# A change to a kernel

A Trainium2 kernel in Tile. Each change is traced through the code before it is run; then its result is given, and at the end why.

## The inputs

From the reference program:

~~~python
D_MODEL = 1024
BATCH = 1
SEQ = 1024
DEPTH = 1
HEAD_DIM = 64
CONV_CH = 256
CONV_WIDTH = 31
N_Q_HEADS = 12
N_KV_HEADS = 4
Q_PER_KV = N_Q_HEADS // N_KV_HEADS
NSA_WIDTH = N_Q_HEADS * HEAD_DIM
MIX_WIDTH = CONV_CH + NSA_WIDTH
KV_WIDTH = N_KV_HEADS * HEAD_DIM
CMP_LEN = 32
CMP_STRIDE = 16
CMP_HIDDEN = 256
SEL_BLOCK = 64
SEL_TOPK = 8
WINDOW = 512
Q_BLOCK = 64
N_BRANCH = 3
FORCED_BONUS = 1000.0
D_FF = -(-8 * D_MODEL // (3 * 256)) * 256
IN_COLS = 2 * CONV_CH + NSA_WIDTH + 6 * KV_WIDTH + N_BRANCH * N_Q_HEADS
EPS = 1e-6
kernel_name = "hymba_conformer_nsa_alibi_trunk"
_drawn_inputs = setup_inputs
def setup_inputs(seed: int = 0) -> dict:
    key = jax.random.key(seed)
    ks = jax.random.split(key, 20)
    f32 = jnp.float32
    def nrm(k, shape, scale):
        return jax.random.normal(k, shape, f32) * scale
    return {
        "x": nrm(ks[0], (BATCH, SEQ, D_MODEL), 1.0),
        "attn_norm": 1.0 + nrm(ks[1], (DEPTH, D_MODEL), 0.05),
        "w_in": nrm(ks[2], (DEPTH, D_MODEL, IN_COLS), D_MODEL ** -0.5),
        "conv_w": nrm(ks[3], (DEPTH, CONV_WIDTH, CONV_CH), CONV_WIDTH ** -0.5),
        "conv_b": nrm(ks[4], (DEPTH, CONV_CH), 0.01),
        "conv_ln_g": 1.0 + nrm(ks[5], (DEPTH, CONV_CH), 0.05),
        "conv_ln_b": nrm(ks[6], (DEPTH, CONV_CH), 0.01),
        "cmp_k_pe": nrm(ks[7], (DEPTH, CMP_LEN, HEAD_DIM), 0.1),
        "cmp_k_w1": nrm(ks[8], (DEPTH, CMP_LEN, HEAD_DIM, CMP_HIDDEN), (CMP_LEN * HEAD_DIM) ** -0.5),
        "cmp_k_w2": nrm(ks[9], (DEPTH, CMP_HIDDEN, HEAD_DIM), CMP_HIDDEN ** -0.5),
        "cmp_v_pe": nrm(ks[10], (DEPTH, CMP_LEN, HEAD_DIM), 0.1),
        "cmp_v_w1": nrm(ks[11], (DEPTH, CMP_LEN, HEAD_DIM, CMP_HIDDEN), (CMP_LEN * HEAD_DIM) ** -0.5),
        "cmp_v_w2": nrm(ks[12], (DEPTH, CMP_HIDDEN, HEAD_DIM), CMP_HIDDEN ** -0.5),
        "w_out": nrm(ks[13], (DEPTH, MIX_WIDTH, D_MODEL), MIX_WIDTH ** -0.5),
        "ffn_norm": 1.0 + nrm(ks[14], (DEPTH, D_MODEL), 0.05),
        "w_gate_up": nrm(ks[15], (DEPTH, D_MODEL, 2 * D_FF), D_MODEL ** -0.5),
        "w_down": nrm(ks[16], (DEPTH, D_FF, D_MODEL), D_FF ** -0.5),
        "final_norm": 1.0 + nrm(ks[17], (D_MODEL,), 0.05),
    }
def setup_inputs(seed=0):
    import zlib
    import numpy as np
    out = dict(_drawn_inputs(seed))
    spreads = {}
    factors = {'conv_b': 8.0,
     'conv_ln_g': 2.922,
     'conv_ln_b': 21.595,
     'cmp_k_pe': 38.743,
     'cmp_v_pe': 2.899}
    for name, (base, spread) in spreads.items():
        noise = np.random.default_rng([zlib.crc32(name.encode()), seed]).standard_normal(out[name].shape)
        drawn = base * np.exp(spread * noise) if base else spread * noise
        out[name] = jnp.asarray(drawn.astype(out[name].dtype))
    for name, factor in factors.items():
        out[name] = (out[name] * factor).astype(out[name].dtype)
    return out
~~~

## The kernel

This version passes the check below. Parts that the changes do not touch are left out, as marked.

~~~python
import itertools
import math
from contextlib import ExitStack, contextmanager
import numpy as np
import concourse.bass as bass
import concourse.tile as tile
from concourse import mybir
from concourse.masks import make_identity
from concourse._compat import with_exitstack
F32 = mybir.dt.float32
F32R = mybir.dt.float32r
AF = mybir.ActivationFunctionType
# ... lines 13 to 15 left out
P = 128
T = 1024
DM = 1024
NT = T // P
KT = DM // P
CONV = 256
WIDTH = 31
HEADS = 12
GROUPS = 4
REP = HEADS // GROUPS
HD = 64
DFF = 2816
NF = DFF // P
# ... lines 29 to 43 left out
WCH = 1096
# ... lines 45 to 62 left out
MIXLAT = 6.0
# ... lines 64 to 67 left out
ACCS = "zs"
# ... lines 69 to 76 left out
def tile_hymba(ctx: ExitStack, tc, x, attn_norm, w_in, conv_w, conv_b, conv_ln_g, conv_ln_b,
# ... lines 78 to 80 left out
    dve, act, pool, pe, sp = nc.vector, nc.scalar, nc.gpsimd, nc.tensor, nc.sync
# ... lines 82 to 84 left out
    cp = ctx.enter_context(tc.tile_pool(name="const", bufs=1, side="left"))
    wp = ctx.enter_context(tc.tile_pool(name="weights", bufs=3, side="left"))
# ... lines 87 to 91 left out
    q_d = tc.dram_tile([2, HEADS * HD, T], F32, name="q_d")
# ... lines 93 to 96 left out
    mix_d = tc.dram_tile([2, DM, T], F32, name="mix_d")
# ... lines 98 to 111 left out
    kc = cp.tile([P, GROUPS, 2, 64], F32R, name="kc")
# ... lines 113 to 115 left out
    def run(gen):
        for _ in gen:
            pass
# ... lines 119 to 122 left out
    class Drive:
        def __init__(self):
            self.t, self.sides = 0.0, []
        def side(self, gen, at=0.0):
# ... lines 127 to 134 left out
        def run(self, main):
            for d in main:
                self.t += d
                for s in list(self.sides):
                    if s[0] <= self.t:
                        self.step(s)
# ... lines 141 to 160 left out
    class Feed:
        def __init__(self, loads, depth=3):
            self.loads, self.out, self.n, self.depth = loads, [], 0, depth
        def ahead(self, upto):
            while len(self.out) < min(upto, len(self.loads)):
                self.out.append(self.loads[len(self.out)]())
        def get(self, held=0):
            self.n += 1
            self.ahead(self.n - held + self.depth - 1)
            return self.out[self.n - 1]
    turn = [0, ACCS]
# ... lines 172 to 175 left out
    def load_w(parts, a, b, eng=pool):
        raw = wp.tile([P, WCH], F32, tag="raw", name="w_raw", bufs=2)
        hi = wp.tile([P, WCH], F32R, tag="whi", name="w_hi")
        lo = wp.tile([P, WCH], F32R, tag="wlo", name="w_lo")
# ... lines 180 to 184 left out
        for c, src in parts:
# ... lines 186 to 193 left out
    def split(hi, lo, src):
        pair = act.copy(hi, src), dve.tensor_sub(lo, src, hi.bitcast(F32))
        lastlo[0] = pair[1]
        return pair
    def norm_rows(dst, src, grow, p, tmp, aside=False):
        ss = p.tile([P, 1], F32, tag="ss", name="ss", bufs=4)
        act.activation(tmp, src, AF.Square, accum_out=ss)
# ... lines 201 to 203 left out
        if aside:
            act.mul(dst, src, rs)
            pool.tensor_mul(dst, dst, grow)
        else:
            dve.scalar_tensor_tensor(dst, src, rs, grow, op0=ALU.mult, op1=ALU.mult)
        return rs
    def transpose_tile(src, hhi, hlo, col, tag="t"):
        for jj in range(2):
            b = bank("tp", tag)
            for k in range(4):
                pe.transpose(b[:, k * P:(k + 1) * P], src[:, (jj * 4 + k) * P:(jj * 4 + k + 1) * P], ident)
            b3 = b.rearrange("p (k t) -> p k t", k=4)
            done = split(hhi[jj][:, :, col:col + P], hlo[jj][:, :, col:col + P], b3)
        return done
    py_stack, py = open_pool("conv", "left")
    pm_stack, pm = open_pool("pm", "left")
    p1_stack, p1 = open_pool("p1", "left")
# ... lines 221 to 224 left out
    def t3(shape, dt, name, bufs=3):
        return p1.tile(shape, dt, tag=name, name=name, bufs=bufs)
    def quarters(h, w):
        if h:
            return [pm.tile([P, 4, 512], F32R, tag=("act", "x1")[w], name="h1", bufs=2) for _ in range(2)]
        return [pa.tile([P, 4, 512], F32R, name=f"h0_{w}_{j}") for j in range(2)]
# ... lines 231 to 238 left out
    def value_tile(ws, g0, dst, t, behind=False):
        hf = t // 4
# ... lines 241 to 244 left out
        if behind:
            order.sort(key=lambda kc: (kc[0] // 4, kc[1] == 1, kc[1], kc[0]))
        for k, c in order:
            wh, wl = ws[k // 4]
            a, b = ((hhi, wh), (hhi, wl), (hlo, wh))[c]
            mm(o[:, :274], a[hf][k // 4][:, k % 4, tt], b[:, k % 4, :], start=n == 0, stop=n == 3 * KT - 1)
            n += 1
            yield 0.117
        vv = p1.tile([P, GROUPS, 2, HD], F32R, tag="vv", name="vv", bufs=2)
        split(vv[:, :, 0, :], vv[:, :, 1, :], o[:, :256].rearrange("p (g d) -> p g d", g=GROUPS))
        dve.tensor_copy(gates[:, t, g0:g0 + 18], o[:, 256:274])
        sp.dma_start(dst[t * P:(t + 1) * P, :, :], vv.bitcast(F32).rearrange("p g s d -> p g (s d)"))
    def value_gates(g0, hf):
        gt = gates[:, hf * 4:hf * 4 + 4, g0:g0 + 18]
# ... lines 259 to 261 left out
    def values(feed, g0, dst, hf):
        ws = [feed.get(), feed.get(1)]
        for t in range(hf * 4, hf * 4 + 4):
            yield from value_tile(ws, g0, dst, t)
        value_gates(g0, hf)
    xts, head = [], []
    def x_load(t):
        if t in (4, 5):
            xts.append(p2.tile([P, DM], F32, tag="xt", name="xt", bufs=2))
        else:
            if t % 2 == 0:
                pair[:] = [pa.tile([P, 2, DM], F32, tag="xc", name="xt", bufs=2)]
            xts.append(pair[0][:, t % 2, :])
        sp.dma_start(xts[t], x[0, t * P:(t + 1) * P, :])
# ... lines 276 to 287 left out
    turn[1] = ACCS3
    g1 = pa.tile([1, DM], F32, name="g1")
    sp.dma_start(g1, attn_norm)
# ... lines 291 to 294 left out
    gain = [bank("gb", "s") for _ in range(2)]
# ... lines 296 to 298 left out
    with tc.issue_after(scaled.ins):
        head.append(first_w[0]())
    x_load(1)
    head.append(first_w[1]())
# ... lines 303 to 306 left out
    first = Feed([lambda c=c: win_chunk(c) for ct in range(2) for c in (CONV + ct * P, ct * P)])
    first.ahead(2)
    for t in range(4):
# ... lines 310 to 314 left out
        run(value_tile(head, 0, vs_d, t, t == 0))
# ... lines 316 to 324 left out
    turn[1] = ACCS
# ... lines 326 to 332 left out
    sp.dma_start(rows[0:62, :], conv_w[0].rearrange("w (a c) -> (w a) c", a=2))
    sp.dma_start(rows[62:64, :], conv_b[0].rearrange("(a c) -> a c", a=2))
    sp.dma_start(rows[64:66, :], conv_ln_g[0].rearrange("(a c) -> a c", a=2))
    sp.dma_start(rows[66:68, :], conv_ln_b[0].rearrange("(a c) -> a c", a=2))
    sp.dma_start(rows[68:84, :], cmp_k_pe[0].rearrange("(j l) d -> j (l d)", l=2))
    sp.dma_start(rows[84:100, :], cmp_v_pe[0].rearrange("(j l) d -> j (l d)", l=2))
    rt = bank("rt", "t")
    pe.transpose(rt[:, :P], rows, ident)
    cols = py.tile([P, P], F32, name="cols")
# ... lines 342 to 344 left out
    cb = p1.tile([P, NT, 64], F32, name="cb")
    ft = p1.tile([P, NT, 16], F32, name="ft")
# ... lines 347 to 354 left out
    def more_tables(late, gap):
# ... lines 356 to 371 left out
        sp.dma_start(hot_d, hot[0:16, :])
# ... lines 373 to 385 left out
    def gemm_t(o, wh, wl, hf):
        n = 0
        for k in range(KT):
            for a, b in ((wh, hhi), (wl, hhi), (wh, hlo)):
                mm(o, a[:, k, :], b[hf][k // 4][:, k % 4, :], start=n == 0, stop=n == 3 * KT - 1)
                n += 1
                yield MM
    def project_d(feed, dst, row, halves, scaled=False):
        wh, wl = feed.get()
        for hf in halves:
            o = acc_bank("zo")
            yield from gemm_t(o, wh, wl, hf)
            zh = p1.tile([P, 512], F32R, tag="zh", name="zh", bufs=2)
            zl = p1.tile([P, 512], F32R, tag="zl", name="zl", bufs=2)
            if scaled:
                sc = qsc[:, row // P:row // P + 1]
                act.mul(zh, o, sc)
                lastlo[0] = dve.scalar_tensor_tensor(zl, o, sc, zh.bitcast(F32), op0=ALU.mult, op1=ALU.subtract)
            else:
                split(zh, zl, o)
            for i, z in ((0, zh), (1, zl)):
                sp.dma_start(dst[i, row:row + P, hf * 512:(hf + 1) * 512], z.bitcast(F32))
    def compress_in(feed, pe_col, out):
        ws = [feed.get(), feed.get(1)]
        xh = pa.tile([P, 8, GROUPS, 68], F32R, tag="xc", name="xh", bufs=2)
        xl = pa.tile([P, 8, GROUPS, 68], F32R, tag="xc", name="xl", bufs=2)
# ... lines 412 to 415 left out
        for hf in range(2):
            for m in range(2):
                wh, wl = ws[m]
                o = acc_bank("zc")
                yield from gemm_t(o, wh, wl, hf)
                for g2 in range(2):
                    for l2 in range(2):
                        src = o[g2 * 64:(g2 + 1) * 64, :].rearrange("p (c j l) -> p j c l", j=8, l=2)[:, :, :, l2]
                        sl = slice(l2 * 64, (l2 + 1) * 64)
                        dh = xh[sl, :, m * 2 + g2, hf * 32:hf * 32 + 32]
                        dl = xl[sl, :, m * 2 + g2, hf * 32:hf * 32 + 32]
                        split(dh, dl, src)
# ... lines 428 to 431 left out
    def compress(xh, xl, feed, w2, tag, out):
        hs = [bank("h0", tag), bank("h1", tag)]
        n = 0
        for jc in range(4):
            wh, wl = feed.get()
            if jc == 1:
                w2r = pa.tile([P, 2, HD], F32, tag="w2r", name="w2r")
# ... lines 439 to 449 left out
        for ht in range(2):
            bc = pa.tile([P, 1], F32, tag="bc", name="bc", bufs=2)
            dve.tensor_scalar(bc, hs[ht][:, 64:65], 0.5, None, op0=ALU.mult)
            af, th = [pa.tile([P, 256], F32, tag="af", name="af", bufs=2) for _ in range(2)]
            dve.tensor_scalar(af.rearrange("p (g n) -> p g n", g=GROUPS),
                              hs[ht][:, :264].rearrange("p (g n) -> p g n", g=GROUPS)[:, :, 0:64],
                              0.5, bc, op0=ALU.mult, op1=ALU.add)
            silu(af, th)
            split(ah[:, ht, :], al[:, ht, :], af)
        sp.dma_start(w2r, w2[0].rearrange("(t p) d -> p t d", p=P))
        w2h = pa.tile([P, 2, P], F32R, tag="w2h", name="w2h")
        w2l = pa.tile([P, 2, P], F32R, tag="w2l", name="w2l")
        for c in range(2):
            split(w2h[:, :, c * HD:(c + 1) * HD], w2l[:, :, c * HD:(c + 1) * HD], w2r)
        out.extend((ah, al, w2h, w2l))
    def compress_k(ah, al, w2h, w2l):
        o = bank("kc", "o")
# ... lines 467 to 471 left out
        split(kc[:, :, 0, :], kc[:, :, 1, :], o[:, :256].rearrange("p (g n) -> p g n", g=GROUPS))
    def compress_v(ah, al, w2h, w2l):
        o = bank("vc", "o")
        dup = pa.tile([P, 2, 2, GROUPS, 2, 64], F32R, tag="xc", name="dup", bufs=2)
        dh, dl = dup[:, 0], dup[:, 1]
        for c in range(2):
            for d, a in ((dh, ah), (dl, al)):
                dve.tensor_copy(d[:, :, :, c, :], a.bitcast(F32).rearrange("p t (g n) -> p t g n", g=GROUPS))
        for g in range(GROUPS):
            n = 0
            for ht in range(2):
                for a, b in ((dh, w2h), (dh, w2l), (dl, w2h)):
                    pe.matmul(o[:, g * HD:(g + 1) * HD], a[:, ht, g, :, :], b[:, ht, 0:HD],
                              start=n == 0, stop=n == 5)
                    n += 1
        o3 = o[:, :256].rearrange("p (g d) -> p g d", g=GROUPS)
        split(vcs[:, :, 0, :], vcs[:, :, 1, :], o3)
    tail = py.tile([P, 2, 30], F32, name="tail")
# ... lines 490 to 510 stand in the diff
        accs = [py.tile([P, 512], F32, tag="cacc", name="cacc", bufs=2) for _ in range(2)]
        for ct in range(2):
            ac = accs[ct]
            dve.tensor_scalar(ac, y[:, ct, 0:512], cols[:, ct:ct + 1], cols[:, 62 + ct:63 + ct], op0=ALU.mult,
                              op1=ALU.add)
            yield 0.0
            for w0 in range(1, WIDTH, 2):
                c2 = cols[:, 2 * w0 + ct:2 * w0 + ct + 3]
                if pace:
                    c2 = py.tile([P, 3], F32, tag="c2", name="c2", bufs=4)
                    pool.tensor_copy(c2, pace[-1])
                    pool.tensor_copy(c2, cols[:, 2 * w0 + ct:2 * w0 + ct + 3])
                for w in range(w0, w0 + 2):
                    c = 2 * (w - w0)
                    dve.scalar_tensor_tensor(ac, y[:, ct, w:w + 512], c2[:, c:c + 1], ac, op0=ALU.mult, op1=ALU.add)
                yield 0.0
        for _ in range(3):
            yield 0.0
        conv_accs[hf] = accs
    conv_accs = {}
    def conv_tail(hf):
        accs = conv_accs[hf]
        for q4 in range(4):
            t = hf * 4 + q4
            b = bank("cl", "t")
            for ct in range(2):
                pe.transpose(b[:, ct * P:(ct + 1) * P], accs[ct][:, q4 * P:(q4 + 1) * P], ident)
            st = py.tile([P, 6], F32, tag="st", name="st", bufs=2)
            dve.bn_stats(st, b[:, :256])
            mv = py.tile([P, 2], F32, tag="mv", name="mv", bufs=2)
            dve.bn_aggr(mv, st)
            rs = py.tile([P, 1], F32, tag="crs", name="crs", bufs=2)
            dve.tensor_scalar(rs, mv[:, 1:2], EPS, None, op0=ALU.add)
            pool.tensor_tensor(rs, rs, mhalf, op=ALU.pow)
            cn = py.tile([P, 256], F32, tag="cn", name="cn", bufs=2)
            dve.tensor_scalar(cn, b[:, :256], mv[:, 0:1], rs, op0=ALU.subtract, op1=ALU.mult)
            for _ in range(2):
# ... lines 548 to 550 left out
            for ct in range(2):
                pe.transpose(b[:, ct * P:(ct + 1) * P], cn[:, ct * P:(ct + 1) * P], ident)
            cf, th = [py.tile([P, 2, P], F32, tag="cn", name="cf", bufs=2) for _ in range(2)]
            for ct in range(2):
                dve.tensor_scalar(cf[:, ct, :], b[:, ct * P:(ct + 1) * P], cols[:, 64 + ct:65 + ct],
                                  cols[:, 66 + ct:67 + ct], op0=ALU.mult, op1=ALU.add)
            silu(cf, th)
            m2 = [py.tile([P, 2, P], F32R, tag=f"m{i}", name="m2") for i in range(2)]
            split(m2[0], m2[1], cf)
            for i in range(2):
                sp.dma_start(mix_d[i, 0:256, t * P:(t + 1) * P].rearrange("(c p) t -> p c t", p=P), m2[i].bitcast(F32))
            yield 0.0
        done.add(("conv", hf))
    done = set()
    def cmp_stage(g, qt):
        i0 = qt * 2
        qc = t3([P, REP, 256], F32R, "qc", 1)
        for w in range(2):
            sp.dma_start(qc[w * 64:(w + 1) * 64].bitcast(F32),
                         q_d[w, g * 192:(g + 1) * 192, i0 * P:(i0 + 2) * P].rearrange("(r d) t -> d r t", d=HD))
        s = t3([P, 6, 64], F32, "cs", 2)
        s4 = s.rearrange("p (i r) n -> p i r n", r=REP)
        yield 0.0
        for il in range(2):
            sb = bank("sc", "s")
            for r in range(REP):
                pe.matmul(sb[:, r * P:(r + 1) * P], qc[:, r, il * P:(il + 1) * P], kc[:, g], start=True, stop=True)
            sb4 = sb[:, :384].rearrange("p (r c n) -> p r c n", r=REP, c=2)
            dve.tensor_tensor(s4[:, il], sb4[:, :, 0, :], cb[:, i0 + il, :].unsqueeze(1).to_broadcast([P, REP, 64]),
# ... lines 580 to 582 left out
        m = p1.tile([P, 6], F32, tag="cm", name="cm", bufs=3)
        dve.tensor_reduce(m, s, axis=AX.X, op=ALU.min)
        dve.tensor_scalar(m, m, CLAMP, None, op0=ALU.min)
        bm = p1.tile([P, 6], F32, tag="bm", name="bm", bufs=3)
        dve.tensor_tensor(bm.rearrange("p (i r) -> p i r", r=REP), m.rearrange("p (i r) -> p i r", r=REP),
                          slo[:, g * REP:(g + 1) * REP].unsqueeze(1).to_broadcast([P, 2, REP]), op=ALU.mult)
        l = p1.tile([P, 6], F32, tag="cl", name="cl", bufs=3)
        for u in range(6):
            act.activation(s[:, u, :], s[:, u, :], AF.Exp, scale=-SLOPES[g * REP + u % REP], bias=bm[:, u:u + 1],
# ... lines 592 to 597 left out
        pool.tensor_tensor(pg.rearrange("p (i r) n -> p i r n", r=REP), s4,
                           gt.unsqueeze(3).to_broadcast([P, 2, REP, 64]), op=ALU.mult)
# ... lines 600 to 606 left out
        for e in range(2):
            src = pt3[e * 64:(e + 1) * 64]
            act.copy(pct[0:64, :, e, :], src)
            dve.tensor_sub(pct[64:128, :, e, :], src, pct[0:64, :, e, :].bitcast(F32))
        sp.dma_start(pc_d[g, qt], pct.bitcast(F32).rearrange("p v e q -> p (v e q)"))
        done.add(("pc", g, qt))
        if qt < 2:
            return
        im = p1.tile([P, 2, 64], F32, tag="im", name="im", bufs=2)
        pool.tensor_tensor(im, s4[:, :, 0, :], s4[:, :, 1, :], op=ALU.add)
        pool.tensor_tensor(im, im, s4[:, :, 2, :], op=ALU.add)
        ib = p1.tile([P, 2, 16], F32, tag="ib", name="ib", bufs=2)
# ... lines 619 to 622 left out
        us = p1.tile([P, 2, 16], F32, tag="us", name="us", bufs=4)
        for il in range(2):
            mx = p1.tile([P, 8], F32, tag="mx", name="mx", bufs=2)
# ... lines 626 to 628 left out
        chosen[g].append(us)
        if qt == 3:
# ... lines 631 to 634 left out
            bt = p1.tile([16, 512], F32, tag="bt", name="bt")
            yield 0.43
            dve.tensor_scalar(bt, ut[0:16, :], BIG, None, op0=ALU.mult)
            sp.dma_start(bias_d[g], bt)
            done.add(("bias", g))
    chosen = [[] for _ in range(GROUPS)]
    def attention(p, bufs, extra, ratio):
        parts = ((0, 1, 2, 3), (4, 5, 6, 7))
        steps = [(part, g, i, br) for part in range(2) for g in range(GROUPS) for i in parts[part] for br in (1, 0)]
# ... lines 644 to 647 left out
        def load_pair(g, i):
            q2 = p.tile([P, REP, 2 * P], F32R, tag="q", name="q2", bufs=bufs["q"])
            for w in range(2):
                sp.dma_start(q2[w * 64:(w + 1) * 64].bitcast(F32),
                             q_d[w, g * 192:(g + 1) * 192, i * P:(i + 2) * P].rearrange("(r d) t -> d r t", d=HD))
            for j in range(2):
                q2s[g, i + j] = [[q2[:, r, j * P:(j + 1) * P]] * 2 for r in range(REP)]
        def load(st):
            part, g, i, br = st
            hf = i // 4
            ns = parts[part][-1] + 1
            if i == parts[part][0]:
                assert not hf or (("kv", g // 2) in done and ("v", g // 2) in done)
                src = (ks_d, kw_d)[br]
                kk = p.tile([P, 2, T], F32R, tag=f"k{br}", name="kt", bufs=bufs["k"])[:, :, :ns * P]
                kf = kk.bitcast(F32)
                sl = src[:, g * 64:(g + 1) * 64, :ns * P].rearrange("w d t -> d w t")
                sp.dma_start(kf[0:64], sl)
                if br == 1 or not hf:
                    sp.dma_start(kf[64:128], sl)
                else:
                    sp.dma_start(kf[64:128, 0, :], sl[:, 0, :])
                    sp.dma_start(kf[64:80, 1, :], hot_d)
                kt[part, g, br] = kk
                vv = p.tile([P, NT, P], F32R, tag=f"v{br}", name="vt", bufs=bufs["v"])[:, :ns, :]
                sp.dma_start(vv.bitcast(F32), (vs_d, vw_d)[br][:ns * P, g, :].rearrange("(k p) d -> p k d", p=P))
                vt[part, g, br] = vv
            if br == 1 and not hf:
# ... lines 676 to 679 left out
                elif i == 3 and g + 1 < GROUPS:
                    load_pair(g + 1, 0)
            elif br == 1:
                cols_i = slice(i * P, (i + 1) * P)
                q2 = p.tile([P, 2, REP, P], F32R, tag="q", name="q2", bufs=bufs["q"])
                qf = q2.bitcast(F32)
                qs = [q_d[w, g * 192:(g + 1) * 192, cols_i].rearrange("(r d) t -> d r t", d=HD) for w in range(2)]
                sp.dma_start(qf[0:64, 0], qs[0])
                sp.dma_start(qf[64:128, 0], qs[1])
                sp.dma_start(qf[0:64, 1], qs[0])
                assert ("bias", g) in done
                il = i - 4
                sp.dma_start(qf[64:80, 1], bias_d[g, :, il * P:(il + 1) * P].unsqueeze(1).to_broadcast([16, REP, P]))
                q2s[g, i] = [[q2[:, w, r, :] for w in range(2)] for r in range(REP)]
        def load_pct(st):
            part, g, i, br = st
            assert ("pc", g, i // 2) in done
            pct = p.tile([P, REP * P], F32R, tag="pct2", name="pct", bufs=2)
            sp.dma_start(pct.bitcast(F32), pc_d[g, i // 2, :, (i % 2) * REP * P:(i % 2 + 1) * REP * P])
            pcts[g, i] = pct
        def scores(st, r):
            part, g, i, br = st
            hf = i // 4
# ... lines 703 to 709 left out
            if r == 0:
                prs[st] = [p.tile([P, REP], F32, tag="l3", name="l3", bufs=26)]
            l3 = prs[st][0]
            q2, kk_ = q2s[g, i][r], kt[part, g, br]
            if hf:
# ... lines 715 to 721 left out
            for a, e in zip(edges, edges[1:]):
# ... lines 723 to 726 left out
                if br == 0 and hf:
# ... lines 728 to 733 left out
                dve.tensor_tensor_reduce(pr[:, a:e], sv, base[:, t0:t0 + e - a], SLOPES[g * REP + r], m,
# ... lines 735 to 737 left out
            prs[st].append(pr)
            if r == REP - 1:
                pace.append(l3)
                dve.tensor_scalar(l3, l3, 1e-30, None, op0=ALU.max)
                dve.reciprocal(l3, l3)
                for r2 in range(REP):
# ... lines 744 to 747 left out
        def transposed(st, kk):
            pt = bank("pt", "t")
            for r in range(REP):
                pe.transpose(pt[:, r * P:(r + 1) * P], prs[st][1 + r][:, kk * P:(kk + 1) * P], ident)
            ph = p.tile([P, REP * P], F32R, tag="ph", name="ph", bufs=bufs["ph"])
            pl = p.tile([P, REP * P], F32R, tag="pl", name="pl", bufs=bufs["ph"])
            split(ph, pl, pt[:, :384])
            return ph, pl
        def product(st, kk, ph, pl):
            part, g, i, br = st
            nk = size(st)
            dur = 0.32
            if br == 1 and kk == 0:
                accs[g, i] = bank("o", "o")
                pe.matmul(accs[g, i][:, :384], vcs[:, g], pcts[g, i], start=True, stop=False)
                dur += 0.16
            o = accs[g, i]
            v = vt[part, g, br][:, i + 1 - nk + kk, :]
            last = br == 0 and kk == nk - 1
            pe.matmul(o[:, :384], v, ph, start=False, stop=False)
            pe.matmul(o[:, :384], v, pl, start=False, stop=last)
            if last:
                ou = p.tile([P, 384], F32, tag="ou", name="ou")
                act.copy(ou[64:128, :], o[64:128, :384])
                dve.tensor_tensor(ou[0:64, :], o[0:64, :384], ou[64:128, :], op=ALU.add)
                oh = p.tile([P, 384], F32R, tag="oh", name="oh")
                act.copy(oh[0:64, :], ou[0:64, :])
                pool.tensor_sub(oh[64:128, :], ou[0:64, :], oh[0:64, :].bitcast(F32))
                r0 = CONV + g * 192
                done.add(("mix", g, i))
                for w in range(2):
                    sp.dma_start(mix_d[w, r0:r0 + 192, i * P:(i + 1) * P].rearrange("(r d) t -> d r t", d=HD),
                                 oh[w * 64:(w + 1) * 64, :].bitcast(F32).rearrange("d (r t) -> d r t", r=REP))
            return dur
        LAG = 2
        room = bufs["pr"] // REP
        def fits(n, want):
            used = sum(1 if st[2] >= 4 else 0.5 for st in steps[max(n, 0):want + 1])
            return math.ceil(used) <= room
        cost = [size(st) * 0.97 * (1 + ratio[st[0]]) for st in steps]
        asked = 0
        pend = []
        for n in range(-1, len(steps)):
            phase[:] = [steps[max(n, 0)][0], n]
            want, ahead = n + 2, 0.0
            while want < len(steps) and fits(n, want) and ahead < LEAD:
                ahead += cost[want - 1]
                want += 1
            want = min(want, len(steps))
            todo = [(st, r) for st in steps[asked:want] for r in range(REP)]
            asked = max(asked, want)
            if n < 0:
                load_pct(steps[0])
# ... lines 801 to 805 left out
            for k in range(m):
                if n >= 0:
                    ph, pl = transposed(steps[n], k)
                    yield 0.33
                    pend.append((steps[n], k, ph, pl))
# ... lines 811 to 822 left out
    def q_load(m):
        return lambda: win_chunk(C_Q + m * P)
    def kv_loads():
        return [lambda c=c, m=m: win_chunk(c + m * P) for m in range(2) for c in (C_KW, C_KS)]
    def kv_project(feed, hf):
        for m in range(2):
            for dst in (kw_d, ks_d):
                yield from project_d(feed, dst, m * P, (hf,))
    def stages_in(g):
        for qt in range(2):
            gaps = iter(STAGE_GAPS)
            for _ in cmp_stage(g, qt):
# ... lines 835 to 842 left out
    def in_turn(main, others, part):
        others = iter(others)
        for n, d in enumerate(main):
            yield d
            if n % part == part - 1:
                yield from next(others, ())
        for o in others:
            yield from o
# ... lines 851 to 853 left out
    def mixed_in(a, b):
        return [ld for pair in itertools.zip_longest(a, b) for ld in pair if ld]
    kvl = kv_loads()
    first.loads += ([lambda m=m: win_chunk(C_KC + m * P) for m in range(2)] + value_loads(C_VW, 18)
                    + mixed_in(w1_loads(cmp_k_w1), [q_load(m) for m in range(4)]) + [q_load(4), q_load(5)]
                    + [lambda m=m: win_chunk(C_VC + m * P) for m in range(2)] + kvl[:1]
                    + mixed_in(w1_loads(cmp_v_w1), kvl[1:3]) + kvl[3:])
    drive = Drive()
    xk, xv, kk, kv = [], [], [], []
    turn[1] = ACCS1
    drive.side(late_rows())
    drive.run(conv_in(first, 0))
    drive.side(tables(ys[0][:, 1, 30:31], 3.0))
    drive.side(taps_in(2.7))
    drive.run(compress_in(first, 68, xk))
    drive.run(values(first, 18, vw_d, 0))
    drive.run(in_turn(compress(*xk, first, cmp_k_w2, "s", kk),
# ... lines 871 to 886 stand in the diff
    drive.run(project_d(first, ks_d, P, (0,)))
    compress_v(*kv)
    p2_stack.close()
    pa_stack.close()
    pc_stack, pc = open_pool("pc", "right")
# ... lines 892 to 898 stand in the diff
        done.add(("q", 0))
        yield from project_d(f1, q_d, 2 * P, (1,), True)
        done.add(("q", 1))
        yield from values(f1, 18, vw_d, 1)
        done.update({("v", 0), ("v", 1)})
        for m in (3, 4):
            yield from project_d(f1, q_d, m * P, (1,), True)
        done.add(("q", 2))
        yield from project_d(f1, q_d, 5 * P, (1,), True)
        done.add(("q", 3))
        for dst in (kw_d, ks_d):
            yield from project_d(f1, dst, 0, (1,))
        done.add(("kv", 0))
# ... lines 912 to 919 stand in the diff
                next(fill)
            return next(s, None)
        return go
    def go_on(s):
        return lambda: next(s, None)
    def rest(s):
        def go():
            next(s, None)
            return sum(s, 0.0)
        return go
    stages = [(g, qt) for g in range(GROUPS) for qt in (2, 3)]
    extra = {}
    for (g, qt), at in zip(stages, CMP_AT):
        s = cmp_stage(g, qt)
        for dt, fn in ((-CMP_PRE, ask(("q", g) if qt > 1 else None, s)), (0, go_on(s)), (CMP_LAT, go_on(s)),
                       (CMP_LAT, go_on(s)), (CMP_LAT + CMP_LAT2, rest(s))):
            extra.setdefault(at + dt, []).append(fn)
    SETS = ((0, 1, 2, 3), (4, 5, 6, 7))
    x1s, h2, pools, acts = {}, {}, {}, {}
    def out_loads():
        return [lambda kq=kq, ch=ch, c=c: load_w(
            [(0, w_out[0, (kq * 4 + 2 * c) * P:(kq * 4 + 2 * c + 2) * P, ch * 512:(ch + 1) * 512])], 2, 512)
            for kq in range(2) for ch in range(2) for c in range(2)]
    def out_loads_k(p):
        pairs = []
        def load(kt, ch):
            if kt % 2 == 0:
# ... lines 947 to 950 left out
                sp.dma_start(pair, w_out[0, kt * P:(kt + 2) * P, ch * 512:(ch + 1) * 512]
                             .rearrange("(k p) c -> p k c", p=P))
                pairs.append(pair)
            raw = pairs[-1][:, kt % 2, :]
            hi = p.tile([P, 512], F32R, tag="ohi", name="o_hi", bufs=2)
            lo = p.tile([P, 512], F32R, tag="olo", name="o_lo", bufs=2)
            act.copy(hi, raw)
            for c in (0, 256):
                q = slice(c, c + 256)
                pool.tensor_sub(lo[:, q], raw[:, q], hi[:, q].bitcast(F32))
            return hi, lo
        return [lambda kt=kq * 4 + k, ch=ch: load(kt, ch) for kq in (1, 0) for ch in range(2) for k in range(4)]
    def ffn_loads(fp):
        return ([lambda c=c: load_w([(0, w_gate_up[0, :, c:c + P])], KT, P)
                 for f in (2 * fp, 2 * fp + 1) for c in (f * P, DFF + f * P)]
                + [lambda f=f: load_w([(0, w_down[0, f * P:(f + 1) * P, :])], 1, DM) for f in (2 * fp, 2 * fp + 1)])
    def set_in(si, p):
        acts[si] = p
        pairs = [p.tile([P, 2, DM], F32, tag="x1", name="x1", bufs=2) for _ in range(2)]
        x1s[si] = [pairs[j // 2][:, j % 2, :] for j in range(4)]
    def x_in(si, ch):
        h = slice(ch * 512, (ch + 1) * 512)
        for t, x1 in zip(SETS[si], x1s[si]):
            sp.dma_start(x1[:, h], x[0, t * P:(t + 1) * P, h])
    def set_norm(si, p):
        pools[si] = p
        h2[si] = [[p.tile([P, 4, 512], F32R, tag=f"h2{w}", name="h2", bufs=2) for _ in range(2)] for w in range(2)]
    def mixed(si, kq):
        return ("conv", si) in done and all(("mix", g, i) in done for g in range((2, GROUPS)[kq]) for i in SETS[si])
    def mix_in(si, kq, p, tag="act", tokens=True):
        assert mixed(si, kq)
        t0, n = SETS[si][0] * P, len(SETS[si]) * P
        mix = [p.tile([P, 4, n], F32R, tag=tag, name="mix", bufs=2) for _ in range(2)]
        src = [mix_d[w, kq * 512:(kq + 1) * 512, t0:t0 + n].rearrange("(k p) t -> p k t", p=P) for w in range(2)]
        for a, b in ((0, 1), (1, 2), (2, 4)):
            for w in range(2):
                if tokens:
                    sp.dma_start(mix[w][:, :, a * P:b * P].bitcast(F32), src[w][:, :, a * P:b * P])
                else:
                    sp.dma_start(mix[w][:, a:b, :].bitcast(F32), src[w][:, a:b, :])
        return mix
    def out_proj(feed, si, tags, mix, ch):
        ws = [feed.get(), feed.get(1)]
        for t, x1 in enumerate(x1s[si]):
            o = bank("wo", tags[t % len(tags)])
            n = 0
            for k in range(4):
                wh, wl = ws[k // 2]
                for a, b in ((0, wh), (0, wl), (1, wh)):
                    pe.matmul(o, mix[a][:, k, t * P:(t + 1) * P], b[:, k % 2, :], start=n == 0, stop=n == 11)
                    n += 1
                    yield MM
            xs = x1[:, ch * 512:(ch + 1) * 512]
            dve.tensor_tensor(xs, o, xs, op=ALU.add)
    def out_proj_k(feed, si, tags):
        for kq in (1, 0):
            mix = mix_in(si, kq, acts[si], tokens=False)
            feed.ahead(feed.n + 2)
# ... lines 1009 to 1011 left out
            yield 0.0 if kq == 1 else MIXLAT
            for ch in range(2):
                os = [bank("wo", tags[t % len(tags)]) for t in range(len(x1s[si]))]
                for k in range(4):
                    wh, wl = feed.get()
                    for t, o in enumerate(os):
                        for n, (a, b) in enumerate(((0, wh), (0, wl), (1, wh))):
                            pe.matmul(o, mix[a][:, k, t * P:(t + 1) * P], b, start=k == 0 and n == 0,
# ... lines 1020 to 1024 left out
    def load_row(row, vec):
        sp.dma_start(row, vec.partition_broadcast(P))
    def norm_space(p):
        a, b = [p.tile([P, 2, DM], F32, tag="act", name="rows", bufs=2) for _ in range(2)]
# ... lines 1029 to 1035 left out
        for t, x1 in enumerate(x1s[si]):
# ... lines 1037 to 1045 left out
    def act_split(aw, f2, af):
        splits[:] = split(aw[:, 0, f2, :], aw[:, 1, f2, :], af)
    def up_part(feed, sets, tags, aws):
        for f2 in range(2):
            gu = {si: [] for si in sets}
            for s in range(2):
                wh, wl = feed.get()
                for si in sets:
                    o = next_bank("gu", tags)
                    gu[si].append(o)
# ... lines 1056 to 1062 left out
            for si in sets:
                af = pools[si].tile([P, 512], F32, tag="af", name="af", bufs=1 + si)
                act.activation(af, gu[si][0], AF.Silu)
                dve.tensor_tensor(af, gu[si][1], af, op=ALU.mult)
                act_split(aws[si], f2, af)
    adds = []
    def down_part(wd, sets, tags, aws, end=False):
        for si in sets:
            for t, x1 in enumerate(x1s[si]):
# ... lines 1072 to 1075 left out
                for ch, h in enumerate(parts):
# ... lines 1077 to 1085 left out
                    adds.append(added)
                    if end:
                        norm_out(si, t, ch, parts, added)
    def down_lead(wd, si, aws):
# ... lines 1090 to 1096 left out
        for group in (sums[:6], sums[6:7], sums[7:]):
            os = [next_bank("dn", ALL) for _ in group]
            for k in range(2):
                for o, (t, ch) in zip(os, group):
                    yield from product(o, k, t, ch)
# ... lines 1102 to 1106 left out
    def ffn(feed, sets, tags):
        aws = new_aws(sets)
        yield from up_part(feed, sets, tags, aws)
        yield 3.0
        wd = [feed.get(), feed.get(1)]
        yield from down_part(wd, sets, tags, aws)
    def half(si, w, kh, th):
        return h2[si][w][kh][:, :, th * 256:(th + 1) * 256]
    def wino_terms(si, tmps):
# ... lines 1116 to 1118 left out
        def less(dst, src, kh, th):
            dve.tensor_sub(dst, src, val(0, kh, th))
            dve.tensor_sub(dst, dst, val(1, kh, th))
        def from_(dst, kh, th, src, behind):
            for b, op in zip(behind, (0, 1)):
                with tc.issue_after(b.ins):
                    if op == 0:
                        dve.tensor_sub(dst, val(0, kh, th), src)
# ... lines 1127 to 1135 left out
    def wino_split(si, p, sums):
        def term(src):
            h, l = [p.tile([P, 4, 256], F32R, tag="term", name="term", bufs=8) for _ in range(2)]
            split(h, l, src)
            return h, l
        t1, t2, t3, t4 = [term(src) for src in sums]
        b11, b21, b22 = [tuple(half(si, w, kh, th) for w in range(2)) for kh, th in ((0, 0), (1, 0), (1, 1))]
        return b11, t1, t2, b21, t3, b22, t4
    def cut(p, src, tag, n):
        h, l = [p.tile([P, src.shape[1], P], F32R, tag=tag + w, name="w_" + tag, bufs=n) for w in ("h", "l")]
        splits[:] = act.copy(h, src), dve.tensor_sub(l, src, h.bitcast(F32))
        return h, l
    def wino_raw(f, g, u):
        for r, c in ((g, f * P), (u, DFF + f * P)):
            sp.dma_start(r, w_gate_up[0, :, c:c + P].rearrange("(k p) c -> p k c", p=P))
# ... lines 1151 to 1163 left out
    def wino_load(f, p, q, raws=None, sums=None):
        if raws is None:
            raw = wp.tile([P, WCH], F32, tag="raw", name="g_raw", bufs=2)[:, :KT * P]
            raws = wino_raw(f, raw.rearrange("p (k c) -> p k c", k=KT),
                            (p, pd)[f % 2 == 0].tile([P, KT, P], F32, tag="uraw", name="u_raw"))
        raw, uraw = raws
# ... lines 1170 to 1172 left out
        for s in sums or wino_sums(raw, uraw, q):
            w.append(cut(p, s, "s", 6))
# ... lines 1175 to 1178 left out
    def some(gen, n):
        for _ in range(n):
            if next(gen, None) is None:
                return
    def wino_up(ws, terms, aw, f2, down, p, tags, between):
# ... lines 1184 to 1194 left out
        af = pd.tile([P, 512], F32, tag="af", name="af", bufs=2)
        product(0, y, True)
        act.copy(af[:, :256], y)
# ... lines 1198 to 1201 left out
        act.copy(af[:, 256:], y)
        product(3, a, True)
        dve.tensor_tensor(af[:, :256], a, af[:, :256], op=ALU.add)
# ... lines 1205 to 1208 left out
        dve.tensor_tensor(af[:, 256:], z, af[:, 256:], op=ALU.add)
        act.activation(af, af, AF.Silu)
        some(down, between[2])
        product(6, y, False)
        dve.tensor_tensor(af[:, :256], y, af[:, :256], op=ALU.mult)
        dve.tensor_tensor(af[:, 256:], c22, af[:, 256:], op=ALU.mult)
        act_split(aw, f2, af)
# ... lines 1216 to 1222 left out
    def wino_ffn(fps, p, terms, ahead, down, behind):
        loads = [lambda f=2 * fp + f2: wino_load(f, p, pd) for fp in fps for f2 in range(2)][1:]
        def down_load(f, own):
            if own:
                return load_w([(0, w_down[0, f * P:(f + 1) * P, :])], 1, DM, dve)
            raw = wp.tile([P, WCH], F32, tag="raw", name="d_raw", bufs=2)[:, :DM]
            sp.dma_start(raw, w_down[0, f * P:(f + 1) * P, :])
            return [x.rearrange("p (o k) c -> p o (k c)", o=1)
                    for x in cut(p, raw.rearrange("p (k c) -> p k c", c=P), "g", 2)]
        for fp in fps:
            aws = new_aws((1,))
            wd = []
            for f2 in range(2):
                if loads and len(ahead) < 2:
                    with issue_after(behind):
                        ahead.append(loads.pop(0)())
                    behind = []
                end = fp == fps[-1] and f2 == 1
                if fp != fps[0]:
                    wd.append(down_load(2 * fp + f2, not end))
                wino_up(ahead.pop(0), terms, aws[1], f2, down, p, ALL, (6, 3, 3) if end else (6, 6, 6))
            run(down)
            if fp == fps[0]:
                ahead.append(loads.pop(0)())
                wd = [down_load(2 * fp + f2, True) for f2 in range(2)]
            down = down_part(wd, (1,), ALL, aws, fp == fps[-1])
        run(down)
    def norm_out(si, t, ch, parts, added):
# ... lines 1251 to 1253 left out
        p, x1, tt, half = last["p"], x1s[si][t], SETS[si][t], parts[ch]
        end, final, grow = tt >= NT - 2, tt == NT - 1, last["grow"]
        if ch == 0:
            last["xn"] = p.tile([P, DM], F32, tag="term", name="xo", bufs=8)
            last["sq"] = p.tile([P, DM], F32, tag="term", name="sq", bufs=8) if end else last["xn"]
            last["ss"] = [p.tile([P, 1], F32, tag="fs", name="fs", bufs=8) for _ in parts]
# ... lines 1260 to 1265 left out
        def store(t0, x_, h, by=sp):
            by.dma_start(out[0, t0 * P:(t0 + 1) * P, h], x_[:, h])
        def scale_of(ss0, ss1):
            rs = p.tile([P, 1], F32, tag="rs", name="rs", bufs=4)
            mean = dve.scalar_tensor_tensor(rs, ss1, 1.0 / DM, ss0, op0=ALU.mult, op1=ALU.add)
# ... lines 1271 to 1283 left out
        lo, hi = (slice(0, 448), slice(448, DM)) if final else (slice(0, 512), slice(512, DM))
        if final:
            x0, x01, ss0 = last["late"]
            with tc.issue_after(added.ins):
                r0, mean = scale_of(*ss0)
            with tc.issue_after(mean.ins):
                dve.tensor_tensor(xn[:, lo], x1[:, lo], grow[:, lo], op=ALU.mult)
            rs, mean = scale_of(ss[0], ss[ch])
            with tc.issue_after(sq.ins):
                by_act(x0, r0, slice(0, 512))
            store(tt - 1, x0, slice(0, 512))
            with tc.issue_after(mean.ins):
                by_dve(x0, x01, r0, slice(512, DM))
            store(tt - 1, x0, slice(512, DM))
            by_act(xn, rs, lo)
        else:
            rs, _ = scale_of(ss[0], ss[ch])
            act.mul(xn[:, lo], x1[:, lo], rs)
            pool.tensor_mul(xn[:, lo], xn[:, lo], grow[:, lo])
        store(tt, xn, lo, act if final else sp)
# ... lines 1304 to 1310 stand in the diff
        while not mixed(0, 0):
            yield -1.0
        mix = mix_in(0, 0, pm)
        set_in(0, pm)
        x_in(0, 0)
        x_in(0, 1)
        yield LEAD_C
        yield from out_proj(feed, 0, "z", mix, 0)
        while not mixed(0, 1):
            yield -1.0
        p1_stack.close()
# ... lines 1322 to 1328 stand in the diff
        yield from ffn_norm_in(0, "z")
        for n in range(NF // 2):
            if n == NF // 2 - 1:
                ahead_of_form()
            yield from ffn(feed, (0,), FT)
    def ahead_of_form():
        assert not out_left
        early["raws"] = wino_raw(2, base[:, :KT * P].rearrange("p (k c) -> p k c", k=KT),
                                 pd.tile([P, KT, P], F32, tag="uraw", name="u_raw"))
        early["terms"] = wino_terms(1, [acts[1].tile([P, 2, DM], F32, tag="act", name="terms", bufs=2)
                                        for _ in range(2)])
        with issue_after(normed):
            early["sums"] = list(wino_sums(*early["raws"], pd))
    early, out_left = {}, [1]
    def second(p):
        set_in(1, p)
        set_norm(1, p)
        grow = py.tile([P, 2, 542], F32, tag="y", name="grow").rearrange("p a b -> p (a b)")[:, :DM]
        load_row(grow, ffn_norm[0])
        yield from out_proj_k(Feed(out_loads_k(p), 2), 1, ALL[:6])
        yield from ffn_norm_in(1, "t", grow)
        out_left.clear()
    BUFS = dict(k=1, v=1, q=2, pr=9, ph=3)
    def conv_rest():
        yield from conv_taps(1)
        yield from conv_tail(1)
    fill, slow = fill_all(), conv_rest()
    with ExitStack():
        drive.run(itertools.islice(fill, FIRST_B))
        drive.rest()
        weave(attention(pc, BUFS, extra, (RATIO_B, RATIO_C)), fill, (RATIO_B, RATIO_C), slow=slow)
        run(slow)
# ... lines 1361 to 1363 left out
        feed.loads += ffn_loads(0)
        FT[:] = ALL
        run(fill)
# ... lines 1367 to 1371 left out
    for t, x1 in enumerate(x1s[0]):
        norm_rows(x1, x1, two[:, 0, :], pools[1], two[:, 1, :])
        gone = sp.dma_start(out[0, t * P:(t + 1) * P, :], x1)
    aws = new_aws((1,))
    ups = up_part(feed, (1,), ALL, aws)
# ... lines 1377 to 1380 left out
    feed.ahead(len(feed.loads))
    run(ups)
# ... lines 1383 to 1385 left out
    wd = [feed.get(), feed.get(1)]
    with tc.manual_schedule(engines={mybir.EngineType.PE}):
        down = down_part(wd, (1,), ALL, aws)
        wino_ffn(range(1, NF // 2), p4, terms, ahead, down, behind)
# ... lines 1390 to 1396 left out
def kernel(**inputs):
# ... lines 1398 to 1400 left out
    from concourse import mybir as _mybir
    from concourse.bass_utils import run_bass_kernel_spmd as _run
    nc = _bacc.Bacc("TRN2", target_bir_lowering=False, num_devices=1)
    arrays, args = {}, []
    for name in _INS:
        a = _np.ascontiguousarray(inputs[name])
        arrays[f"in_{name}_dram"] = a
        args.append(nc.dram_tensor(f"in_{name}_dram", a.shape, _mybir.dt.from_np(a.dtype), kind="ExternalInput").ap())
    for i, (shape, dtype) in enumerate(_OUTS):
        dt = _mybir.dt.from_np(_np.dtype(dtype))
        args.append(nc.dram_tensor(f"out_{i}_dram", shape, dt, kind="ExternalOutput").ap())
# ... lines 1412 to 1416 left out
~~~

## The check

Each version is built for the chip and then run in the instruction-level simulator with its race detector on. The run must end, and the outputs must be finite and agree with the reference within bounds. A version can fail by a data race, a semaphore race, a deadlock, NaN or inf, wrong values, a read of memory that it has not written, or a refusal by the build. The simulator fills memory that was never written with NaN and refuses most reads of bytes that still belong to an earlier tile. Tile gives a tile its slot at its first write; tiles of one tag take their slots in the order in which the code first writes them, while other ready work may be reordered; a deadlock over slots is found when the kernel is built.

## Change 1, to the kernel above

~~~diff
--- before.py
+++ after.py
@@ -490,21 +490,22 @@
     pool.memset(tail, 0.0)
     def conv_loads():
         return [lambda c=c: win_chunk(c) for ct in range(2) for c in (CONV + ct * P, ct * P)]
-    def conv_in(feed, hf, wide=False):
-        y = py.tile([P, 2, 30 + 512], F32, tag="y", name="y")
-        pool.tensor_copy(y[:, :, 0:30], tail)
-        for ct in range(2):
+    def conv_in(feed, hf, cts=(0, 1), gate=None):
+        if 0 in cts:
+            ys[hf] = py.tile([P, 2, 30 + 512], F32, tag="y", name="y")
+            pool.tensor_copy(ys[hf][:, :, 0:30], tail)
+        y = ys[hf]
+        for ct in cts:
             os = []
             for s in range(2):
                 os.append(acc_bank("cv"))
                 wh, wl = feed.get()
                 yield from gemm_t(os[s], wh, wl, hf)
-            sg = p1.tile([P, 512], F32, tag="zh", name="sg", bufs=2)
+            sg = gate or p1.tile([P, 512], F32, tag="zh", name="sg", bufs=2)
             act.activation(sg, os[0], AF.Tanh, scale=0.5)
             dve.scalar_tensor_tensor(y[:, ct, 30:], sg, 1.0, os[1], op0=ALU.add, op1=ALU.mult)
         if hf == 0:
             pool.tensor_copy(tail, y[:, :, 512:])
-        ys[hf] = y
     ys = {}
     def conv_taps(hf):
         y = ys[hf]
@@ -871,16 +872,18 @@
                       [project_d(first, q_d, m * P, (0,), True) for m in range(4)], 24))
     turn[1] = ACCS2
     drive.run(project_d(first, q_d, 4 * P, (0,), True))
+    fifth = project_d(first, q_d, 5 * P, (0,), True)
+    drive.run(itertools.islice(fifth, 12))
     compress_k(*kk)
     drive.side(more_tables(kc[:, 0, 0, 0:1].bitcast(F32), 3.0))
     drive.side(stages_in(0), drive.t + 4.0)
-    drive.run(project_d(first, q_d, 5 * P, (0,), True))
+    drive.run(fifth)
     drive.run(compress_in(first, 84, xv))
     drive.side(stages_in(1))
     drive.run(project_d(first, kw_d, 0, (0,)))
     drive.side(conv_tail(0), drive.t + 10.0)
     drive.side(stages_in(2))
-    turn[1] = "t"
+    turn[1] = "to"
     drive.run(in_turn(compress(*xv, first, cmp_v_w2, "z", kv),
                       [project_d(first, dst, r, (0,)) for dst, r in ((ks_d, 0), (kw_d, P))], 24))
     drive.side(stages_in(3))
@@ -892,7 +895,7 @@
     turn[1] = "z"
     def fill_b():
         f1 = Feed([q_load(0), q_load(1)] + value_loads(C_VS, 0) + [q_load(2)] + value_loads(C_VW, 18)
-                  + [q_load(m) for m in (3, 4, 5)] + kv_loads() + conv_loads())
+                  + [q_load(m) for m in (3, 4, 5)] + kv_loads() + conv_loads()[:2])
         for m in (0, 1):
             yield from project_d(f1, q_d, m * P, (1,), True)
         yield from values(f1, 0, vs_d, 1)
@@ -912,8 +915,7 @@
         for dst in (kw_d, ks_d):
             yield from project_d(f1, dst, P, (1,))
         done.add(("kv", 1))
-        yield from conv_in(f1, 1)
-        done.add(("conv", "in"))
+        yield from conv_in(f1, 1, (0,))
     def ask(k, s):
         def go():
             while k and k not in done:
@@ -1304,7 +1306,7 @@
         by_dve(xn, x1, rs, hi)
         store(tt, xn, hi)
     last = {}
-    feed = Feed(out_loads() + [ld for fp in range(NF // 2) for ld in ffn_loads(fp)])
+    feed = Feed(out_loads()[:4] + conv_loads()[2:] + out_loads()[4:] + [ld for fp in range(NF // 2) for ld in ffn_loads(fp)])
     FT = ["z"]
     def fill_all():
         yield from fill_b()
@@ -1322,7 +1324,8 @@
         last["p3"], p = open_pool("p3", "left")
         mix2 = mix_in(0, 1, p, "h21")
         yield from out_proj(feed, 0, "z", mix, 1)
-        yield MIXLAT
+        yield from conv_in(feed, 1, (1,), p.tile([P, 512], F32, tag="af", name="sg"))
+        done.add(("conv", "in"))
         for ch in range(2):
             yield from out_proj(feed, 0, "z", mix2, ch)
         set_norm(0, p)
~~~

### Trace

1. The hunks in order.
 - `conv_in` takes `cts` and `gate`. `ys[hf]` is set at the start when 0 is in `cts`, the `py` tile "y" is made once, and `sg` may come from outside.
 - `fifth`: the projection of q rows 5*P is cut after 12 yields, with `compress_k` (PSUM tag "o") between the parts.
 - `turn[1] = "to"`: accumulator banks now rotate over tags "t" and "o" during `compress` of v.
 - `fill_b`: `f1` gets only the first two of `conv_loads()`.
 - `fill_b`: the end is now `conv_in(f1, 1, (0,))`, and the `("conv", "in")` mark is gone from there.
 - `feed`: `conv_loads()[2:]` is placed after the first four `out_loads()`.
 - `fill_all`: `conv_in(feed, 1, (1,), p.tile(... tag="af"))` replaces `yield MIXLAT`, then marks `("conv", "in")`.

2. Does the first call `conv_in(first, 0)` still work? `cts` is (0, 1), so `ys[0]` is made, columns 0:30 are copied from `tail`, both `ct` run with 4 weight pairs, and `tail` is refilled from `y[:, :, 512:]`. `tables(ys[0][:, 1, 30:31], 3.0)` comes after. `first` still holds 4 conv chunks. This closes.

3. `fifth`: does `itertools.islice(fifth, 12)` end the generator? The name `fifth` keeps it alive, and `drive.run(fifth)` continues at yield 13. Of 24 matmuls in `gemm_t`, about the first 12 are issued, then `compress_k` issues matmuls in a bank of tag "o", then the group resumes. The two groups lie in separate tiles, hence separate banks, so a `start` in one does not clear the other's bits; the Trainium skill's PSUM page puts the clearing at one bank and its written quadrants. `kk` was filled by the earlier `compress(*xk, ...)`. This closes.

4. `turn[1] = "to"`: accumulators of `project_d` during `compress` of v go to tags "t" and "o". `compress` uses tag "z" for its two long-lived banks, so these are not displaced. Each `project_d` accumulator is read by `split` soon after and is then free, before `compress_v` takes "o". No cycle shows. The body of `acc_bank` is left out.

5. Weight order of `f1`: two q loads, values, and so on, then `kv_loads()`, then 2 conv chunks for `ct` 0 (`CONV`, then 0). `conv_in(f1, 1, (0,))` calls `get` twice. Count agrees.
 Weight order of `feed`: `out_loads()` runs kq 0: ch 0 (c 0, 1), ch 1 (c 0, 1), then kq 1. `out_proj(feed, 0, "z", mix, 0)` takes 2, `out_proj(..., mix, 1)` takes 2, `conv_in` takes `conv_loads()[2:]` (2, for `ct` 1), and the loop takes 4. Count agrees.

6. Destination of the second half: `ys[1]` was made in `fill_b` from `py`, which stays open; `y[:, 1, 30:]` is written by the new call. `sg` is a tile of pool p3 with [P, 512] F32, and p1 is closed by then, so the gate argument is needed and is used. A tile as a truth value in `gate or ...` is on unseen builder code.

7. The operands of the second half: `gemm_t(os[s], wh, wl, hf)` reads `b[hf][k // 4]` with `hf` = 1, that is `hhi[1][0]`, `hhi[1][1]`, `hlo[1][0]`, `hlo[1][1]`. Where do these live? `quarters(h, w)` gives for h = 1: `pm.tile([P, 4, 512], F32R, tag=("act", "x1")[w], name="h1", bufs=2) for _ in range(2)`. Each tag has 2 slots, and the two tiles of `h1` fill them: 2 x 8 KiB in "act" and 2 x 8 KiB in "x1". The lines that call `quarters` are left out, but the h = 1 branch and the shape of the reads fit no other tiles.

8. Who else takes those slots? `fill_all` after `fill_b`: `mix = mix_in(0, 0, pm)` makes two tiles `p.tile([P, 4, n], F32R, tag=tag, ..., bufs=2)` with tag "act" in `pm`, n = 512. Then `set_in(0, pm)` makes two `[P, 2, DM]` tiles with tag "x1" in `pm`, and `x_in` writes them. So all four slots of `h1` go to `mix` and `x1`. Before the change the last read of `h1` was `conv_in(f1, 1)` in `fill_b`, ahead of `mix_in`. After the change, `conv_in(feed, 1, (1,), ...)` reads `h1` after both `out_proj` calls on `mix`.

9. Is it a stale read or a wait? A tile's release depends on all its accessors, so the release of `h1` now follows the `ct` 1 matmuls: 2 chunks x 24 matmuls, reading `hhi[1]` and `hlo[1]`. The first DMA into `mix[0]` needs a slot of "act", which is held by `hhi[1]` until those matmuls are done. Reordering could help only if those matmuls could go ahead of everything that needs `mix`.

10. Can they go ahead? The conv accumulators are `acc_bank("cv")` with `turn[1] = "z"` in force since before `fill_b`, and the two `out_proj` calls take `bank("wo", "z")` four times each. Tiles of one tag are first written in code order. So "cv" in tag "z" may be first written only after the eight "wo" banks have been. The first "wo" bank is first written by `pe.matmul(o, mix[a]...)`, which needs `mix`.
 The cycle: `mix` waits for release of `h1`; `h1` waits for the `ct` 1 matmuls; these wait for their "z" bank, behind the "wo" banks; "wo" waits for `mix`.
 The weights add a second cycle: `whi`/`wlo` have 3 slots, and the conv chunks are loads five and six of `feed`. Load 5 needs the slots of chunk pairs that the `out_proj` matmuls read.

11. Does another line break it? `hhi[1]` is not copied elsewhere, no tile of `mix` is in another pool for this call (only `mix2` uses p3 with tag "h21"), and `x1` for the set also needs the "x1" slots while `dve.tensor_tensor(xs, o, xs, ...)` needs `x1` to free each "wo" bank. That is one more edge in the same direction.

12. The gating of `slow` on `("conv", "in")` sits in left-out lines of `weave`; it does not matter to the build's finding.

13. Weighing: the counts, the `fifth` split and the bank tags hold. The moved half of the convolution reads `h1` after its slots have been asked for by `mix` and `x1`, and the slot order of tag "z" closes a circle on every schedule. The forecast is a deadlock over slots, found when the kernel is built, ahead of any stale read in the simulator.

Verdict before the run: it deadlocks (chance of passing: 4 in 100).

### Result

The version deadlocked.

~~~text
DeadlockException: Deadlock detected!
Tile x1_5405 (needed by I-5407, InstDMACopy from kernel.py::976) is waiting for a slot of tag 'x1' (without tag= or offset=, a tile's tag is its name) of pool 'pm' (bufs=2); all of that tag's slots are held by h1_133, h1_134.
Tile grow_11265 (needed by I-11266, InstDMACopy from kernel.py::1028) is waiting for a slot of tag 'y' of pool 'conv' (bufs=1); all of that tag's slots are held by y_5013.
Tile mix_5397 (needed by I-5399, InstDMACopy from kernel.py::990) is waiting for a slot of tag 'act' of pool 'pm' (bufs=2); all of that tag's slots are held by h1_129, h1_130.
Tile w_hi_5887 (needed by I-5890, InstTensorCopy from kernel.py::187) is waiting for a slot of tag 'whi' of pool 'weights' (bufs=3); all of that tag's slots are held by w_hi_5647, w_hi_5657, w_hi_5667.
Tile w_raw_6099 (needed by I-6102, InstDMACopy from kernel.py::186) is waiting for a slot of tag 'raw' of pool 'weights' (bufs=2); all of that tag's slots are held by w_raw_5886, w_raw_5895.
Tile c2_9730 (needed by I-9731, InstTensorCopy from kernel.py::522) is waiting for a slot of tag 'c2' (without tag= or offset=, a tile's tag is its name) of pool 'conv' (bufs=4); all of that tag's slots are held by c2_9115, c2_9281, c2_9410, c2_9562.
If the tiles on a line above must be live at the same time, raise bufs= for their tag or give some of them another tag.
  line 1415, in kernel: with _tile.TileContext(nc, schedule_with_timeline_sim=True) as tc:
~~~

## Why change 1 failed

Another version passed the same check. Against the failing version (the hunks that bear on the fault; 2 others are left out):

~~~diff
--- before.py
+++ after.py
@@ -490,22 +490,21 @@
     pool.memset(tail, 0.0)
     def conv_loads():
         return [lambda c=c: win_chunk(c) for ct in range(2) for c in (CONV + ct * P, ct * P)]
-    def conv_in(feed, hf, cts=(0, 1), gate=None):
-        if 0 in cts:
-            ys[hf] = py.tile([P, 2, 30 + 512], F32, tag="y", name="y")
-            pool.tensor_copy(ys[hf][:, :, 0:30], tail)
-        y = ys[hf]
-        for ct in cts:
+    def conv_in(feed, hf, wide=False):
+        y = py.tile([P, 2, 30 + 512], F32, tag="y", name="y")
+        pool.tensor_copy(y[:, :, 0:30], tail)
+        for ct in range(2):
             os = []
             for s in range(2):
                 os.append(acc_bank("cv"))
                 wh, wl = feed.get()
                 yield from gemm_t(os[s], wh, wl, hf)
-            sg = gate or p1.tile([P, 512], F32, tag="zh", name="sg", bufs=2)
+            sg = p1.tile([P, 512], F32, tag="zh", name="sg", bufs=2)
             act.activation(sg, os[0], AF.Tanh, scale=0.5)
             dve.scalar_tensor_tensor(y[:, ct, 30:], sg, 1.0, os[1], op0=ALU.add, op1=ALU.mult)
         if hf == 0:
             pool.tensor_copy(tail, y[:, :, 512:])
+        ys[hf] = y
     ys = {}
     def conv_taps(hf):
         y = ys[hf]
@@ -895,7 +900,7 @@
     turn[1] = "z"
     def fill_b():
         f1 = Feed([q_load(0), q_load(1)] + value_loads(C_VS, 0) + [q_load(2)] + value_loads(C_VW, 18)
-                  + [q_load(m) for m in (3, 4, 5)] + kv_loads() + conv_loads()[:2])
+                  + [q_load(m) for m in (3, 4, 5)] + kv_loads() + conv_loads())
         for m in (0, 1):
             yield from project_d(f1, q_d, m * P, (1,), True)
         yield from values(f1, 0, vs_d, 1)
@@ -915,7 +920,8 @@
         for dst in (kw_d, ks_d):
             yield from project_d(f1, dst, P, (1,))
         done.add(("kv", 1))
-        yield from conv_in(f1, 1, (0,))
+        yield from conv_in(f1, 1)
+        done.add(("conv", "in"))
     def ask(k, s):
         def go():
             while k and k not in done:
@@ -1306,7 +1331,7 @@
         by_dve(xn, x1, rs, hi)
         store(tt, xn, hi)
     last = {}
-    feed = Feed(out_loads()[:4] + conv_loads()[2:] + out_loads()[4:] + [ld for fp in range(NF // 2) for ld in ffn_loads(fp)])
+    feed = Feed(out_loads() + [ld for fp in range(NF // 2) for ld in ffn_loads(fp)])
     FT = ["z"]
     def fill_all():
         yield from fill_b()
@@ -1322,10 +1347,10 @@
             yield -1.0
         p1_stack.close()
         last["p3"], p = open_pool("p3", "left")
-        mix2 = mix_in(0, 1, p, "h21")
+        mix2 = mix_tiles(p, "h21")
+        mix_rest(mix2)
         yield from out_proj(feed, 0, "z", mix, 1)
-        yield from conv_in(feed, 1, (1,), p.tile([P, 512], F32, tag="af", name="sg"))
-        done.add(("conv", "in"))
+        yield MIXLAT
         for ch in range(2):
             yield from out_proj(feed, 0, "z", mix2, ch)
         set_norm(0, p)
~~~

The moved half of the convolution reads `h1` after the code has asked for its slots. `quarters` gives the second-half tiles tags "act" and "x1" of `pm`, two slots each. Then `mix_in(0, 0, pm)` wants both "act" slots and `set_in(0, pm)` both "x1" slots. The message shows these waits: `mix_5397` on `h1_129`, `h1_130`, and `x1_5405` on `h1_133`, `h1_134`.

By the language's rule a tile's release depends on all its accessors, so `h1` now waits for the 48 matmuls of `conv_in(feed, 1, (1,), ...)`. Their weights are loads five and six of `feed`. With three "whi" slots, load five takes load two's slot, which the first `out_proj` frees only by reading `mix`. The report agrees: `w_hi_5887`, likely load four, waits on three held tiles. So `mix` waits for `h1`, `h1` for the convolution, the convolution for weight slots, and those for `mix`. `grow_11265` waiting on `y_5013` is likely downstream, as `y` is unfinished.

The repair returns all four `conv_loads()` to `f1`, runs `conv_in(f1, 1)` whole in `fill_b`, takes them out of `feed` and restores `yield MIXLAT`. The last read of `h1` then precedes `mix_in`: a cure.

On a chip. The build stops while the instructions are being ordered, so no program exists and nothing reaches a chip.

The trace in hindsight. Steps 7 to 10 decided it; the message names the same `h1`, `mix` and `x1` holders. Recounted: 2 chunks x 24 matmuls, 8 "wo" banks, conv chunks fifth and sixth in `feed`.

Step 7 inferred from left-out calls that `hhi` and `hlo` are `h1`; the result supports it. Step 10's "z" bank edge rests on the unseen `acc_bank`, and the report lists no bank wait; its "second cycle" through "whi" is the one the report shows. Step 6's doubt over `gate or ...` is settled: tiles traced much later, such as `grow_11265`, are reported. Step 11's claim that nothing else copies `hhi[1]` also rests on left-out lines.

To carry over. When a change moves a late read of a tile past code that asks for the same tag's slots, check whether that read waits, through bank or weight slots, on work that needs the new tile.
